# A change to a kernel

A Trainium2 kernel in raw Bass. Each change is traced through the code before it is run; then its result is given, and at the end why.

## The inputs

From the reference program:

~~~python
D_MODEL = 1024
BATCH = 1
SEQ = 512
DEPTH = 2
N_HEADS = 16
HEAD_DIM = D_MODEL // N_HEADS
D_FF = -(-8 * D_MODEL // (3 * 256)) * 256
N_A_LAYERS = DEPTH // 2
N_B_LAYERS = DEPTH - N_A_LAYERS
BLOCK = 128
ROPE_THETA = 10000.0
NORM_EPS = 1e-6
DILATED_BRANCHES = ((128, 1), (512, 4), (2048, 16))
N_A_LAYERS_2 = DEPTH // 2
N_B_LAYERS_2 = DEPTH - N_A_LAYERS_2
HG_HEADS = 8
HG_DIM = D_MODEL // HG_HEADS
HG_CHUNK = 32
SW_Q_HEADS = 16
SW_KV_HEADS = 4
SW_HEAD_DIM = D_MODEL // SW_Q_HEADS
SW_GROUP = SW_Q_HEADS // SW_KV_HEADS
SW_WINDOW = 128
REL_BUCKETS = 32
REL_MAX_DIST = 128
FFN_DIM = 2816
CONV_WIDTH = 3
ALPHA = (2.0 * DEPTH) ** 0.25
BETA = (8.0 * DEPTH) ** -0.25
LN_EPS = 1e-5
RMS_EPS = 1e-6
_drawn_inputs = setup_inputs
def setup_inputs(seed=0):
    out = dict(first_inputs(seed))
    for name, value in second_inputs(seed + 1).items():
        if name != "x":
            out[name + "_2"] = value
    return out
def setup_inputs(seed=0):
    import zlib
    import numpy as np
    out = dict(_drawn_inputs(seed))
    spreads = {}
    factors = {'norm_mix': 3.402,
     'norm_kv': 8.0,
     'norm_ffn': 3.038,
     'norm_final': 2.821,
     'hgrn_lb_logits_2': 4.947,
     'hgrn_gnorm_w_2': 29.438,
     'swa_sinks_2': 31.274,
     'rel_bias_2': 4.545,
     'ffn_conv_b_2': 8.0}
    for name, (base, spread) in spreads.items():
        noise = np.random.default_rng([zlib.crc32(name.encode()), seed]).standard_normal(out[name].shape)
        drawn = base * np.exp(spread * noise) if base else spread * noise
        out[name] = __import__('jax').numpy.asarray(drawn.astype(out[name].dtype))
    for name, factor in factors.items():
        out[name] = (out[name] * factor).astype(out[name].dtype)
    return out
~~~

## The kernel

This version passes the check below. Parts that the changes do not touch are left out, as marked.

~~~python
from contextlib import ExitStack
import numpy as np
import concourse.bass as bass
from concourse import mybir
F32 = mybir.dt.float32
F32R = mybir.dt.float32r
I32 = mybir.dt.int32
ALU = mybir.AluOpType
ACT = mybir.ActivationFunctionType
P = 128
S = 512
D = 1024
KT = D // P
SB = S // P
FF = 2816
FT = FF // P
HEADS = 16
HD = D // HEADS
PAIRS = HEADS // 2
HG = 8
WINDOW = 128
BUCKETS = 32
MAX_DIST = 128
SCALE = float(HD) ** -0.5
# ... lines 25 to 28 left out
SLOTS = 3
SLAB = 1024
LINE = 512
TRI = 1280
Q_AT = {3: 0, 2: 512, 0: 896, 1: 1024}
K_AT = {0: 0, 1: 512, 3: 896, 2: 1024}
# ... lines 35 to 37 left out
KV_SLABS = 4
# ... lines 39 to 49 left out
CONST_COLS = _at
LEVELS = 8
class Phase:
    def __init__(self, name, iters, slots):
        self.name, self.iters, self.slots = name, iters, slots
# ... lines 55 to 58 left out
PHASES = [
# ... lines 60 to 70 left out
    _p.first, _p.seen = _n, list(_seen)
# ... lines 72 to 75 left out
PH = {p.name: p for p in PHASES}
_order = [_s for _p in PHASES for _ in range(_p.iters) for _s in _p.slots]
BACK = [min([n - m for m in range(max(n - 4, 0), n) if _order[m] == _order[n]], default=4) for n in range(TOTAL_SLABS)]
SUM_BANK = [6, 7, 0, 1, 2, 3, 4, 5]
ROWS = ["final", "lnmg0", "lnmb0", "lnfg0", "lnfb0", "lnmg1", "lnmb1", "lnfg1", "lnfb1"]
def following(ph, i, k):
    per = len(ph.slots)
    if k >= per:
        if not isinstance(i, int) or i + 1 < ph.iters:
            return following(ph, i + 1, k - per)
        nxt = PHASES.index(ph) + 1
        if nxt == len(PHASES):
            return None
        return following(PHASES[nxt], 0, k - per)
    slot = ph.slots[k]
    each = ph.slots.count(slot)
    return ph.first + i * per + k, slot, ph.seen[slot] + i * each + ph.slots[:k + 1].count(slot)
def back(ph, i, k):
    n, _, _ = following(ph, i, k)
# ... lines 95 to 97 left out
def program(nc, x_t, weights, vectors, conv, consts, levels, sinks, buckets, onehot, rows_d, out_t):
    with ExitStack() as ctx:
        def sb(name, shape, dt=F32):
            return ctx.enter_context(nc.sbuf_tensor(name, shape, dt))
        def sem(name):
            return ctx.enter_context(nc.semaphore(name))
        lead = (nc.sbuf_base + (-nc.sbuf_base) % 32) % LINE
        hT = sb("hT", [P, KT, S])
        xh = sb("xh", [P, KT, S], F32R)
        xl = sb("xl", [P, KT, S], F32R)
        raw = [sb(f"raw{k}", [P, SLAB]) for k in range(SLOTS)]
        wh = [sb(f"wh{k}", [P, SLAB], F32R) for k in range(SLOTS)]
        wl = [sb(f"wl{k}", [P, SLAB], F32R) for k in range(SLOTS)]
# ... lines 111 to 123 left out
        root, inv, power = (norms[:, k * SB:(k + 1) * SB] for k in (14, 15, 16))
# ... lines 125 to 127 left out
            def __init__(self, stage, at=0):
                self.stage, self.at = stage, at
# ... lines 130 to 139 left out
        ps = ctx.enter_context(nc.psum_tensor("ps", [P, 8, S], F32))
        scratch = nc.dram_tensor("bias_rows", (HEADS, 3 * WINDOW), F32, kind="Internal").ap()
# ... lines 142 to 146 left out
        def w3(t, k):
            return t[:, k * P:(k + 1) * P]
# ... lines 149 to 154 left out
        class Signal:
            def __init__(self, name, adds):
                if name not in signals:
                    signals[name] = [sem(name), 0]
                self.sem, self.before = signals[name]
                signals[name][1] += adds
            def __call__(self, n):
                return self.sem, n + self.before
        raw_ready = [sem(f"raw_ready{k}") for k in range(SLOTS)]
        hi_done, lo_done, w_used = sem("hi_done"), sem("lo_done"), sem("w_used")
        vec_in, consts_in, conv_in = sem("vec_in"), sem("consts_in"), sem("conv_in")
# ... lines 166 to 169 left out
        def fetch(sp, ph, i, k, wait=True):
            n, slot, _ = following(ph, i, k)
            if wait:
                sp.wait_ge(lo_done, n - back(ph, i, k) + 1)
            src = weights[n] if isinstance(n, int) else weights[bass.ds(n, 1)].rearrange("a p c -> (a p) c")
            sp.dma_start(raw[slot][:, :], src).then_inc(raw_ready[slot], 16)
        def split_hi(act, ph, i, k, wait=True):
            f = following(ph, i, k)
            if f is None:
                return
            n, slot, seen = f
            act.wait_ge(raw_ready[slot], seen * 16)
            if wait and not (isinstance(n, int) and n < SLOTS):
                act.wait_ge(w_used, n - back(ph, i, k) + 1)
            act.activation(wh[slot][:, :], raw[slot][:, :], ACT.Copy).then_inc(hi_done, 1)
        def split_lo(dve, ph, i, k):
            f = following(ph, i, k)
            if f is None:
                return
            n, slot, _ = f
            dve.wait_ge(hi_done, n + 1)
            dve.tensor_tensor(wl[slot][:, :], raw[slot][:, :], wh[slot][:, :].bitcast(F32),
                              ALU.subtract).then_inc(lo_done, 1)
        def products(pe, out, w_hi, w_lo, m_hi, m_lo, first, last, **kw):
            pe.matmul(out, w_hi, m_hi, start=first, stop=False, **kw)
            pe.matmul(out, w_hi, m_lo, start=False, stop=False, **kw)
            return pe.matmul(out, w_lo, m_hi, start=False, stop=last, **kw)
        def project(pe, ph, i, k, out, mh, ml, x_ready=None, between=None):
            n, slot, _ = following(ph, i, k)
            pe.wait_ge(lo_done, n + 1)
            for t in range(KT):
                if x_ready is not None:
                    pe.wait_ge(x_ready[0], x_ready[1] + t + 1)
                mm = products(pe, out, w3(wh[slot], t), w3(wl[slot], t), mh[:, t, :], ml[:, t, :],
                              t == 0, t == KT - 1)
                if t == KT - 1:
                    mm.then_inc(w_used, 1)
                elif between is not None:
                    between(t)
            if between is not None:
                between(KT - 1)
        def project_two(pe, ph, outs, r, second_free):
            for t in range(KT):
                pe.wait_ge(r.x_ready, r.tiles + t + 1)
                for k in range(2):
                    n, slot, _ = following(ph, 0, k)
                    if t == 0:
                        pe.wait_ge(lo_done, n + 1)
                        if k == 1 and second_free is not None:
                            pe.wait_ge(*second_free)
                    mm = products(pe, outs[k], w3(wh[slot], t), w3(wl[slot], t), xh[:, t, :], xl[:, t, :],
                                  t == 0, t == KT - 1)
# ... lines 222 to 229 stand in the diff
                self.slabs = len(ph.slots) if ph.iters == 2 else len(ph.slots) // 2
                self.rounds = (self.slabs - 3) // 2 if self.slabs > 4 else 0
            def at(self, half, k):
                return (half, k) if self.ph.iters == 2 else (0, half * self.slabs + k)
            def unit(self, pe, half, k, t, jj):
                _, slot, _ = following(self.ph, *self.at(half, k))
                w = slice((t * 4 + jj) * P, (t * 4 + jj + 1) * P)
                return products(pe, ps[:, SUM_BANK[half * 4 + jj], :], wh[slot][:, w], wl[slot][:, w],
                                self.mh[:, 2 * k + t, :], self.ml[:, 2 * k + t, :], k == 0 and t == 0,
                                k == self.slabs - 1 and t == 1)
            def early_unit(self, pe, k, t, jj=0):
# ... lines 241 to 247 stand in the diff
                        n, _, _ = following(self.ph, *self.at(half, k))
                        pe.wait_ge(lo_done, n + 1)
# ... lines 250 to 258 stand in the diff
                            if last and jj < 3:
                                mm.then_inc(self.tile_sum.sem, 1)
                        mm.then_inc(w_used, 1)
            def tile_done(self, n):
                half, jj = divmod(n - 1, 4)
# ... lines 264 to 266 left out
            def pe(self, pe, ready):
# ... lines 268 to 270 left out
                def slab(half, k, i_expr=None):
                    c = k if i_expr is None else 2 * i_expr + k
                    n = ph.first + half * self.slabs + c
                    slot = ph.slots[k]
                    pe.wait_ge(lo_done, n + 1)
                    for jj in range(4):
                        bank = ps[:, SUM_BANK[half * 4 + jj], :]
                        for t in range(2):
# ... lines 279 to 285 left out
                            first = i_expr is None and k == 0 and t == 0
                            last = i_expr is None and k == self.slabs - 1 and t == 1
# ... lines 288 to 311 left out
            def loop_split(self, split, eng, half, c, k):
                n0, slot, seen0 = following(self.ph, half, k + 2)
# ... lines 314 to 321 left out
            def fetches(self, sp):
# ... lines 323 to 327 left out
                for half in range(2):
                    if self.rounds:
                        with sp.Fori(0, self.rounds) as c:
                            for k in range(2):
                                n0, slot, _ = following(ph, half, k)
                                sp.wait_ge(lo_done, 2 * c + (n0 - 1))
                                src = weights[bass.ds(2 * c + n0, 1)].rearrange("a p c -> (a p) c")
# ... lines 335 to 340 left out
            def __init__(self, n, gains, source):
                self.n, self.gain, self.source = n, gains, source
                self.tiles = n * KT
# ... lines 344 to 382 left out
        narrow_ready, spread_done = Signal("narrow_ready", 0), Signal("spread_done", 0)
        def rms_pe_sums(pe, r, bank):
            pe.wait_ge(r.acc_done, r.tiles + KT)
            for b in range(SB):
                mm = pe.matmul(ps[:, bank, b:b + 1], acc[:, b * P:(b + 1) * P], ones[:, 0:1], start=True, stop=True)
            mm.then_inc(r.sum_done, 1)
        def rms_act_narrow(act, r, bank):
            act.wait_ge(r.sum_done, r.n + 1)
            act.activation(root[:, :], ps[:, bank, 0:SB], ACT.Sqrt, scale=1.0 / D,
                           bias=small[:, 0:1]).then_inc(r.root_done, 1)
# ... lines 393 to 395 left out
        def rms_pe_spread(pe, n, bank):
            pe.wait_ge(narrow_ready.sem, n)
            for b in range(SB):
                mm = pe.matmul(ps[:, bank, b * P:(b + 1) * P], inv[:, b:b + 1].broadcast_to([P, P]), const("ident"),
                               start=True, stop=True)
            mm.then_inc(spread_done.sem, 1)
        def rms_dve_spread(dve, r, n, bank):
            dve.wait_ge(spread_done.sem, n)
            dve.tensor_scalar(rstd[:, :], ps[:, bank, :], 1.0, None, ALU.mult).then_inc(r.rstd_ready, 1)
        def add_half(dve, o, half, scale=None, after=None):
# ... lines 406 to 418 left out
            def __init__(self, o, r, sq):
                self.o, self.r, self.sq = o, r, sq
# ... lines 421 to 724 left out
        def tok_rows(pool, o):
            for dst, name in ((grow, o.g), (brow, o.b)):
                if name is not None:
                    src = bass.AP(tensor=rows_d.tensor, offset=ROWS.index(name) * D, ap=[[0, P], [1, D]])
                    pool.dma_start(dst, src).then_inc(o.rows_in.sem, 16)
        def tok_pool(pool, o, slab):
            pool.wait_ge(*o.turned(KT))
            pool.wait_ge(w_used, slab)
# ... lines 733 to 742 left out
        def tok_last_pool(pool, o):
            pool.wait_ge(*o.rows_in(32))
            for b in range(SB - 1):
                h = tokens(b, 1)
                pool.wait_ge(last_normed, b + 1)
                pool.tensor_tensor(h, h, grow[:, S:D], ALU.mult).then_inc(last_scaled, 1)
                pool.wait_ge(last_scaled, b + 1)
                pool.tensor_tensor(h, h, brow[:, S:D], ALU.add).then_inc(last_final, 1)
        class Heads:
            def __init__(self, kind, ph):
# ... lines 753 to 770 stand in the diff
                    self.x2h, self.x2l = a("x2h", [P, KT, S], F32R), a("x2l", [P, KT, S], F32R)
                    self.x2h_done, self.x2_ready = sem("x2h"), sem("x2")
                    self.cosr, self.sinr = const("cos"), const("sin")
                    self.swap = [a(f"swap{n}", [P, S]) for n in range(2)]
                    self.negm, self.den, self.inv = a("negm", [P, 8]), a("den", [P, 8]), a("inv", [P, 8])
                    self.max_done, self.exp_done = sem("dil_max_done"), sem("dil_exp_done")
                    self.inv_done, self.tables = sem("dil_inv_done"), sem("dil_tables")
# ... lines 778 to 785 stand in the diff
        ROWS_AT = [(3, 0, 4 * P), (2, 4 * P, 3 * P), (0, 7 * P, P), (1, 8 * P, 2 * P)]
        last_shift, last_normed = sem("last_shift"), sem("last_normed")
        last_scaled, last_final = sem("last_scaled"), sem("last_final")
        def flat(b0, b1):
            return ps[:, b0:b1, :].rearrange("p b s -> p (b s)")
# ... lines 791 to 794 left out
        def k_bank(j):
            return 6 if j else 7
        def q_bank(j):
            return 7 if j else 6
        def v_bank(j):
            return (6 if j < PAIRS - 1 else 7) if j else 5
        def vT_bank(j):
            return 6 if 0 < j < PAIRS - 1 else 7
        def k_slab(j):
            return 3 * j + (j == 0)
        def q_slab(j):
            return 3 * j + (j > 0)
        def v_slab(j):
            return 3 * j + 2
        def heads_scores(pe, a, j):
            pe.wait_ge(*a.qs_ready(j + 1))
# ... lines 811 to 818 stand in the diff
                q = slice(i * P, (i + 1) * P)
                for hh in range(2):
                    rows = slice(hh * HD, (hh + 1) * HD)
                    mm = pe.matmul(flat(3 * hh, 3 * hh + 3)[:, at:at + n], a.qs[rows, q], a.ks[rows, 0:n],
                                   start=True, stop=True)
                    if i == 1:
                        mm.then_inc(a.z_done.sem, 1)
        def heads_turn(pe, a, j, hh):
            pe.wait_ge(*a.p_ready(2 * j + hh + 1))
            out = flat(3 * hh, 3 * hh + 3)
            for kb in range(SB):
                for i in range(kb, SB):
                    c, at = Q_AT[i] + kb * P, K_AT[kb] + (i - kb) * P
                    mm = pe.transpose(out[:, at:at + P], a.prob[hh][:, c:c + P], const("ident"))
            mm.then_inc(a.pT_done.sem, 1)
        def heads_values(pe, a, j):
            pe.wait_ge(*a.pt_ready(2 * j + 2))
            pe.wait_ge(*a.v_ready(j + 1))
            if j + 1 < PAIRS:
                pe.wait_ge(*a.qs_ready(j + 2))
            else:
                pe.wait_ge(*a.o_ready(j))
# ... lines 841 to 845 left out
            mm.then_inc(a.pv_done.sem, 1)
        def heads_vT(pe, a, j):
            pe.wait_ge(*a.vs_ready(j + 1))
            bank = vT_bank(j)
# ... lines 850 to 852 left out
        def heads_pe(pe, a, o, kvh, kvl):
            for j in range(PAIRS - 1):
# ... lines 855 to 857 left out
                else:
                    pe.wait_ge(*a.v_ready(j + 1))
                project(pe, a.ph, 0, k_slab(j + 1), ps[:, k_bank(j + 1), :], kvh, kvl)
                if j:
                    pe.wait_ge(*a.o_ready(j))
                else:
                    pe.wait_ge(*a.v_ready(1))
# ... lines 865 to 867 left out
                pe.wait_ge(*a.ks_ready(j + 2))
# ... lines 869 to 878 left out
            pe.wait_ge(*a.o_ready(PAIRS - 1))
# ... lines 880 to 884 left out
            pe.wait_ge(*a.pt_ready(2 * j + 1))
            for t in range(2):
                o.early_unit(pe, 0, t, 2)
            heads_turn(pe, a, j, 1)
            for k, t, jj in ((1, 0, 2), (1, 1, 2), (2, 0, 0)):
                o.early_unit(pe, k, t, jj)
# ... lines 891 to 907 stand in the diff
            project(pe, a.ph, 0, k_slab(0), ps[:, k_bank(0), :], a.x2h, a.x2l, x_ready=(a.x2_ready, 0),
                    between=lambda t: rms_pe_spread(pe, 2, 2) if t == 3 else None)
            project(pe, a.ph, 0, v_slab(0), ps[:, v_bank(0), :], a.x2h, a.x2l)
            heads_pe(pe, a, o_dil, a.x2h, a.x2l)
        def heads_hi(act, a, k):
            split_hi(act, a.ph, 0, k)
        def heads_lo(dve, a, k):
            split_lo(dve, a.ph, 0, k)
        def stick_weights_act(act, a, j, hh):
            act.wait_ge(*a.z_done(2 * j + hh + 1))
            src = flat(3 * hh, 3 * hh + 3)[:, 0:TRI]
            act.activation(a.stay[hh][:, :], src, ACT.Sigmoid, scale=-SCALE).then_inc(a.stay_ready, 1)
            act.activation(a.brk[hh][:, :], src, ACT.Sigmoid, scale=SCALE).then_inc(a.brk_ready, 1)
# ... lines 921 to 927 left out
        def swap_act(act, a, n, which, bank):
            act.wait_ge(a.cos_done, n)
            for c in range(4):
                src = ps[(c ^ 1) * 32:(c ^ 1) * 32 + 32, bank, :]
                m = act.activation(a.swap[which][c * 32:(c + 1) * 32, :], src, ACT.Copy)
            m.then_inc(a.swapped, 1)
        def v_act(act, a, j):
            act.wait_ge(*a.vT_done(j + 1))
            act.activation(a.v[:, :, :, :], ps[:, vT_bank(j), :].rearrange("p (b e d) -> p b e d", b=SB, e=2),
                           ACT.Copy).then_inc(a.v_ready.sem, 1)
# ... lines 938 to 968 stand in the diff
            heads_hi(act, a, 3)
            heads_hi(act, a, 4)
            for j in range(PAIRS):
                if j + 1 < PAIRS:
                    v_act(act, a, j)
# ... lines 974 to 990 left out
        def take(dve, a, j, dst, slab, bank):
            dve.wait_ge(w_used, a.ph.first + slab + 1)
            return dve.tensor_tensor(dst[:, :], ps[:, bank, :], rstd[:, :], ALU.mult)
# ... lines 994 to 1014 left out
        def dil_scale_dve(dve, a, j, hh):
# ... lines 1016 to 1018 left out
            dve.reciprocal(a.inv[:, cs], a.den[:, cs]).then_inc(a.inv_done, 1)
# ... lines 1020 to 1024 left out
        def rope_cos_dve(dve, a, dst, slab, bank):
            dve.wait_ge(w_used, a.ph.first + slab + 1)
            dve.tensor_tensor(dst[:, :], ps[:, bank, :], a.cosr[:, :], ALU.mult).then_inc(a.cos_done, 1)
        def rope_sin_dve(dve, a, n, which, dst, ready):
# ... lines 1029 to 1034 left out
            else:
                dve.scalar_tensor_tensor(out=s[:, :], in0=s[:, :], scalar=SCALE, in1=a.sinr[:, :], op0=ALU.mult,
                                         op1=ALU.mult).then_inc(a.sin_done, 1)
                dve.wait_ge(a.sin_done, n)
                dve.scalar_tensor_tensor(out=dst[:, :], in0=dst[:, :], scalar=SCALE, in1=s[:, :], op0=ALU.mult,
# ... lines 1040 to 1076 stand in the diff
            dve.tensor_tensor(a.sinr[:, :], a.sinr[:, :], rstd[:, :], ALU.mult).then_inc(a.tables, 1)
        def dilated_dve(dve, a):
            dve.wait_ge(a.tables, 2)
            rope_cos_dve(dve, a, a.qs, q_slab(0), q_bank(0))
            rope_cos_dve(dve, a, a.ks, k_slab(0), k_bank(0))
            rope_sin_dve(dve, a, 1, 0, a.qs, a.qs_ready)
            rope_sin_dve(dve, a, 2, 1, a.ks, a.ks_ready)
            take(dve, a, 0, a.vs, v_slab(0), v_bank(0)).then_inc(a.vs_ready.sem, 1)
            heads_lo(dve, a, 3)
            for j in range(PAIRS):
# ... lines 1087 to 1093 left out
                else:
                    take(dve, a, j, a.vs, v_slab(j), v_bank(j)).then_inc(a.vs_ready.sem, 1)
# ... lines 1096 to 1109 left out
        class Window:
            def __init__(self, ph):
# ... lines 1112 to 1137 left out
        def win_scores_pe(pe, a, j):
# ... lines 1139 to 1145 left out
            for i, at, k0, n in W_ROWS:
                q = slice(i * P, (i + 1) * P)
                for part in range(3):
                    for hh in range(2):
                        rows = slice(hh * HD, (hh + 1) * HD)
                        qq = (a.ql if part == 2 else a.qh)[b][rows, q]
                        kk = (a.kl if part == 1 else a.kh)[rows, t, k0:k0 + n]
# ... lines 1153 to 1522 left out
        def halves(ap, m, side):
            return ap.rearrange("p (b e m) -> p b e m", e=2, m=m)[:, :, side, :]
# ... lines 1525 to 1532 left out
        def spread(t, m):
            return t.broadcast_to([P, S // (2 * m), m])
# ... lines 1535 to 1701 left out
        def dve_head(dve, g, i, attn, proj):
# ... lines 1703 to 1740 left out
            if attn:
# ... lines 1742 to 1752 left out
                oh = g.oh[:, at, :].rearrange("p a s -> p (a s)")
                ol = g.ol[:, at, :].rearrange("p a s -> p (a s)")
# ... lines 1755 to 1782 left out
        def hgrn_dve(dve, g):
            lb0, lb1 = (vec[:, VEC_AT[n]:VEC_AT[n] + KT] for n in ("lb0", "lb1"))
            dve.tensor_tensor(lbs[:, 1, :], lb0, lb1, ALU.subtract).then_inc(g.lb_diff, 1)
# ... lines 1786 to 1800 left out
        small_ops, stick_zeroed = sem("small_ops"), sem("stick_zeroed")
        stick = Heads("stick", PH["stick"])
        up0 = Up("up0")
        dil = Heads("dilated", PH["dilated"])
        up1 = Up("up1", residual=True)
        residual = up1.residual
        hg = Hgrn(PH["hgrn"])
# ... lines 1808 to 1816 stand in the diff
        o_up2 = Tok(PH["down2"], up2.ah, up2.al, "layer", "lnfg0", "lnfb0", [7, 6, 0, 1, 2, 3, 4, 5])
        o_win = Tok(PH["window_out"], win.oh, win.ol, "layer", "lnmg1", "lnmb1", [6, 7, 0, 1, 2, 3, 4, 5], (1, 2, 3))
        o_up3 = Tok(PH["down3"], up3.ah, up3.al, "last", "lnfg1", "lnfb1", None)
        for o, before in ((o_hg, o_up1), (o_up2, o_hg), (o_win, o_up2), (o_up3, o_win)):
            o.residual_ready = before.affine(SB)
        r_in = Rms(0, "mix0", None)
# ... lines 1823 to 1825 left out
        table, one_hot, rows = stick.table, stick.one_hot, stick.rows
        up_sq = up0.sq
        bias_rows_ready, bias_written, bias_loaded = sem("bias_rows"), sem("bias_written"), sem("bias_loaded")
        sinks_in, sinks_neg = sem("sinks_in"), sem("sinks_neg")
        @block.sync
        def _(sp):
            fetch(sp, PH["stick"], 0, 0, wait=False)
# ... lines 1833 to 1841 stand in the diff
                fetch(sp, PH["stick"], 0, k)
            for o, up in ((o_stick, "up0"), (o_up0, "dilated"), (o_dil, "up1"), (o_up1, "hgrn"),
                          (o_hg, "up2"), (o_up2, "window"), (o_win, "up3"), (o_up3, None)):
                o.fetches(sp)
# ... lines 1846 to 1856 left out
            for b in range(SB):
                for half in range(2):
                    if half == 1 and b < SB - 1:
                        sp.wait_ge(last_final, b + 1)
                    else:
                        sp.wait_ge(*o_up3.final(b + half + 1))
                    sp.dma_start(out_t[b * P:(b + 1) * P, half * S:(half + 1) * S],
                                 tokens(b, half)).then_inc(out_done, 16)
            sp.wait_ge(out_done, 16 * 2 * SB)
        @block.gpsimd
        def _(pool):
# ... lines 1868 to 1871 left out
            pool.memset(stick.diag[:, :], 0.0).then_inc(stick.diag_made, 1)
# ... lines 1873 to 1905 left out
        def _(pe):
            pe.wait_ge(ones_made, 4)
            stick_pe(pe, stick, r_in)
            o_stick.pe(pe, lambda e, last: e.wait_ge(*stick.o_ready(PAIRS)))
            up_pe(pe, up0, r_ffn0, lambda: rms_pe(pe, r_ffn0, 5))
            o_up0.pe(pe, lambda e, last: e.wait_ge(*up0.a_ready(FT if last else FT - 2)))
            dilated_pe(pe, dil, r_mix1)
            o_dil.pe(pe, lambda e, last: e.wait_ge(*dil.o_ready(PAIRS)))
            up_pe(pe, up1, r_ffn1, lambda: rms_pe(pe, r_ffn1, 5))
            tok_pe(pe, o_up1, lambda e, last: e.wait_ge(*up1.a_ready(FT if last else FT - 2)))
            hgrn_pe(pe, hg, o_up1)
            tok_pe(pe, o_hg, lambda e, last: e.wait_ge(hg.o_ready, HG))
            up_pe(pe, up2, o_hg, None)
            tok_pe(pe, o_up2, lambda e, last: e.wait_ge(*up2.a_ready(FT if last else FT - 2)))
            window_pe(pe, win, o_up2)
            tok_pe(pe, o_win, lambda e, last: e.wait_ge(win.o_ready, PAIRS))
            up_pe(pe, up3, o_win, None)
            tok_pe(pe, o_up3, lambda e, last: e.wait_ge(*up3.a_ready(FT if last else FT - 2)))
        @block.scalar
        def _(act):
            act.wait_ge(ones_made, 4)
            act.activation(tiny[:, 0:1], tiny[:, 0:1], ACT.Copy)
            split_hi(act, PH["stick"], 0, 0, wait=False)
# ... lines 1929 to 1944 stand in the diff
            act.wait_ge(bias_written, 16)
            Out_then_rms(o_stick, r_ffn0, up_sq).act(act)
            split_hi(act, up0.start, 0, 2)
            rms_act_root(act, r_ffn0, 5, D, 0)
            up_act(act, up0)
            Out_then_rms(o_up0, r_mix1, up_sq).act(act)
            for j in range(KT):
                if j == 0:
                    act.wait_ge(*o_up0.tile_done(KT))
                act.activation(dil.x2h[:, j, :], hT[:, j, :], ACT.Copy, scale=gain("kv", j)).then_inc(dil.x2h_done, 1)
# ... lines 1955 to 1972 left out
        def _(dve):
            dve.wait_ge(ones_made, 4)
            split_lo(dve, PH["stick"], 0, 0)
            dve.wait_ge(vec_in, 16)
# ... lines 1977 to 1991 stand in the diff
            split_lo(dve, up0.start, 0, 2)
            rms_dve_rstd(dve, r_ffn0)
            dve.wait_ge(r_ffn0.rstd_ready, r_ffn0.n + 1)
            up_dve(dve, up0)
            Out_then_rms(o_up0, r_mix1, up_sq).dve(dve)
            dve.wait_ge(r_mix1.acc_done, r_mix1.tiles + KT)
            for j in range(KT):
                dve.wait_ge(dil.x2h_done, j + 1)
                dve.scalar_tensor_tensor(out=dil.x2l[:, j, :], in0=hT[:, j, :], scalar=gain("kv", j),
                                         in1=dil.x2h[:, j, :].bitcast(F32), op0=ALU.mult,
                                         op1=ALU.subtract).then_inc(dil.x2_ready, 1)
                if j == 3:
                    rms_dve_narrow(dve, r_mix1)
                if j == 5:
                    rms_dve_spread(dve, r_mix1, 2, 2)
                    dve.wait_ge(r_mix1.rstd_ready, r_mix1.n + 1)
# ... lines 2008 to 2013 left out
            dve.wait_ge(r_ffn1.rstd_ready, r_ffn1.n + 1)
# ... lines 2015 to 2025 left out
def constants():
    q = np.arange(P)
    table = np.zeros((P, CONST_COLS), np.float32)
    def put(name, a):
        at, w = CONST_AT[name]
# ... lines 2031 to 2058 left out
def kernel(x, norm_mix, w_qkv_a, w_o_a, norm_kv, w_kv, w_q_b, w_o_b, norm_ffn, w_gate, w_up, w_down, norm_final,
# ... lines 2060 to 2064 left out
    def host(a):
        return np.ascontiguousarray(a)
    def columns(w):
        w = host(w)
        return w.reshape(KT, P, w.shape[1] // P, P).transpose(2, 1, 0, 3).reshape(-1, P, SLAB)
    def halves(w):
        w = host(w)
        return w.reshape(w.shape[0] // (2 * P), 2, P, 2, S).transpose(3, 0, 2, 1, 4).reshape(-1, P, SLAB)
    def interleave(*parts):
        return np.stack(parts, axis=1).reshape(-1, P, SLAB)
    def pairwise(q, k, v):
        slabs = interleave(k, q, v)
        slabs[[0, 1]] = slabs[[1, 0]]
        return slabs
    def wide(w):
        return host(w).reshape(2, 4, P, 4 * HD).transpose(0, 2, 1, 3).reshape(-1, P, SLAB)
    paired = np.concatenate([np.arange(h * HD, (h + 1) * HD) for pair in PAIR_HEADS for h in pair])
    qkv, kv = host(w_qkv_a)[0], host(w_kv)
    hin = host(hgrn_w_in_2)[0]
# ... lines 2084 to 2090 stand in the diff
        interleave(columns(hin[:, D:2 * D]), columns(hin[:, :D]), columns(hin[:, 2 * D:3 * D]), columns(hin[:, 3 * D:])),
        halves(host(hgrn_w_out_2)[0]),
        interleave(columns(fin[0][:, :FF]), columns(fin[0][:, FF:])), halves(host(ffn_w_out_2)[0]),
        columns(skv[:, :4 * HD]), wide(skv[:, 4 * HD:]), columns(host(swa_w_q_2)[0][:, paired]),
# ... lines 2095 to 2128 left out
~~~

## The check

Each version is built for the chip and then run in the instruction-level simulator with its race detector on. The run must end, and the outputs must be finite and agree with the reference within bounds. A version can fail by a data race, a semaphore race, a deadlock, NaN or inf, wrong values, a read of memory that it has not written, or a refusal by the build. The simulator fills memory that was never written with NaN and refuses most reads of bytes that still belong to an earlier tile. The race detector takes semaphore waits and drains, with what follows from them, as order. Queue order serves between TensorE's matmuls and transposes, except in the row-tile case below; on another engine it does not order a compute instruction's write after an earlier compute instruction's read, whatever the distance. It also counts as data races, when nothing orders them, two engines on one PSUM bank and 32-partition quadrant, reads included; two matmuls from different row tiles of one tiling mode into one bank and quadrant; and two Pool instructions in which different Q7 cores both read or both write the same 16 partitions, the cores being counted from each operand's start partition. A wait on an engine's compute instruction covers its earlier compute instructions. Most reads of SBUF or PSUM bytes last written under another tensor's name are refused, padding included.

## Change 1, to the kernel above

~~~diff
--- before.py
+++ after.py
@@ -222,8 +222,8 @@
                     if t == KT - 1:
                         mm.then_inc(w_used, 1)
         class Out:
-            def __init__(self, ph, mh, ml, early=False):
-                self.ph, self.mh, self.ml, self.early = ph, mh, ml, early
+            def __init__(self, ph, mh, ml, early=False, late=None):
+                self.ph, self.mh, self.ml, self.early, self.late = ph, mh, ml, early, late
                 self.ahead = 3 if early else 2
                 self.tile_sum = Signal("tile_sum", KT - 2)
                 self.h_ready = Signal("h_ready", KT)
@@ -241,7 +241,9 @@
                 if t == 0:
                     n, _, _ = following(self.ph, *self.at(0, k))
                     pe.wait_ge(lo_done, n + 1)
-                self.unit(pe, 0, k, t, jj)
+                mm = self.unit(pe, 0, k, t, jj)
+                if self.late[k] == [] and (t, jj) == (1, 3):
+                    mm.then_inc(w_used, 1)
             def short_pe(self, pe, ready):
                 for half in range(2):
                     for k in range(self.slabs):
@@ -250,9 +252,11 @@
                         last = k == self.slabs - 1
                         tiles = [0, 1, 2, 3]
                         if half == 0 and not last:
-                            tiles = [3, 1]
+                            tiles = self.late[k]
+                            if not tiles:
+                                continue
                         for jj in tiles:
-                            if half == 0 and k == 0 and jj == 1:
+                            if half == 0 and (jj == 1 and k == 0 or last and jj == 0):
                                 ready(pe, True)
                             for t in range(2):
                                 mm = self.unit(pe, half, k, t, jj)
@@ -753,18 +757,22 @@
                 self.kind, self.ph = kind, ph
                 a = Arena(kind)
                 self.oh, self.ol = a("oh", [P, KT, S], F32R), a("ol", [P, KT, S], F32R)
-                self.qs, self.ks, self.vs = a("qs", [P, S]), a("ks", [P, S]), a("vs", [P, S])
-                self.v = a("v", [P, SB, 2, HD])
+                self.qs, self.ks = a("qs", [P, S]), a("ks", [P, S])
+                if kind == "stick":
+                    self.v = a("v", [P, SB, D])
+                else:
+                    self.vs = a("vs", [P, S])
+                    self.v = a("v", [P, SB, 2, HD])
                 self.prob = [a(f"p{hh}", [P, TRI]) for hh in range(2)]
                 self.pt = [a(f"pt{hh}", [P, TRI]) for hh in range(2)]
                 if kind == "stick":
                     self.stay = [a(f"stay{hh}", [P, TRI]) for hh in range(2)]
                     self.brk = [a(f"brk{hh}", [P, TRI]) for hh in range(2)]
                     self.left, self.diag = [a(f"left{hh}", [P, TRI]) for hh in range(2)], a("diag", [P, S])
-                    self.sq = a("sq", [P, 2, S])
+                    self.sq = self.pt[0][:, 0:2 * S].rearrange("p (b s) -> p b s", b=2)
                     self.one_hot = cst[:, CONST_COLS:CONST_COLS + 3 * WINDOW]
                     self.table = cst[:, CONST_COLS + 3 * WINDOW:CONST_COLS + 3 * WINDOW + HEADS]
-                    self.rows = a("rows", [P, 3 * WINDOW])
+                    self.rows = self.pt[1][:, 0:3 * WINDOW]
                     self.stay_ready, self.brk_ready = sem("stick_stay_ready"), sem("stick_brk_ready")
                     self.scan_done, self.diag_made = sem("stick_scan_done"), sem("stick_diag_made")
                 else:
@@ -778,8 +786,12 @@
                     self.cos_done, self.swapped = sem("dil_cos_done"), sem("dil_swapped")
                     self.sin_done = sem("dil_sin_done")
                 self.qs_ready, self.ks_ready = Signal("pair_qs_ready", PAIRS), Signal("pair_ks_ready", PAIRS)
-                self.vs_ready, self.vT_done = Signal("pair_vs_ready", PAIRS), Signal("pair_vT_done", PAIRS)
-                self.v_ready, self.z_done = Signal("pair_v_ready", PAIRS), Signal("pair_z_done", HEADS)
+                if kind == "stick":
+                    self.v_ready = sem("stick_v_ready")
+                else:
+                    self.vs_ready, self.vT_done = Signal("pair_vs_ready", PAIRS), Signal("pair_vT_done", PAIRS)
+                    self.v_ready = Signal("pair_v_ready", PAIRS)
+                self.z_done = Signal("pair_z_done", HEADS)
                 self.p_ready, self.pT_done = Signal("pair_p_ready", HEADS), Signal("pair_pT_done", HEADS)
                 self.pt_ready, self.pv_done = Signal("pair_pt_ready", HEADS), Signal("pair_pv_done", PAIRS)
                 self.oh_ready, self.o_ready = Signal("pair_oh_ready", PAIRS), Signal("pair_o_ready", PAIRS)
@@ -811,8 +823,6 @@
             pe.wait_ge(*a.ks_ready(j + 1))
             if j:
                 pe.wait_ge(*a.pt_ready(2 * j))
-            elif a.kind == "stick":
-                pe.wait_ge(bias_rows_ready, 1)
             for i, at, n in ROWS_AT:
                 if j == 0 and i == 1:
                     pe.wait_ge(*a.vs_ready(1))
@@ -891,17 +901,119 @@
             heads_values(pe, a, j)
             for k, t, jj in ((2, 1, 0), (2, 0, 2), (2, 1, 2)):
                 o.early_unit(pe, k, t, jj)
+        V_SLABS = 8
+        def sk_slab(j):
+            return V_SLABS + 2 * j
+        def sq_slab(j):
+            return V_SLABS + 2 * j + 1
+        def stick_v_pe(pe, a, r, group, after):
+            for kk in range(4):
+                n, slot, _ = following(a.ph, 0, 4 * group + kk)
+                pe.wait_ge(lo_done, n + 1)
+                for t in range(2):
+                    if group == 0:
+                        pe.wait_ge(r.x_ready, r.tiles + 2 * kk + t + 1)
+                    w = slice(t * S, (t + 1) * S)
+                    for b in range(SB):
+                        at = slice(b * P, (b + 1) * P)
+                        mm = products(pe, ps[:, 4 * group + b, :], xh[:, 2 * kk + t, at], xl[:, 2 * kk + t, at],
+                                      wh[slot][:, w], wl[slot][:, w], kk == 0 and t == 0, kk == 3 and t == 1)
+                    if t == 1:
+                        mm.then_inc(w_used, 1)
+                    if (kk, t) in after:
+                        after[kk, t]()
+        def stick_project(pe, a, slab, bank, tiles):
+            n, slot, _ = following(a.ph, 0, slab)
+            if tiles[0] == 0:
+                pe.wait_ge(lo_done, n + 1)
+            for t in tiles:
+                mm = products(pe, ps[:, bank, :], w3(wh[slot], t), w3(wl[slot], t), xh[:, t, :], xl[:, t, :],
+                              t == 0, t == KT - 1)
+            if tiles[-1] == KT - 1:
+                mm.then_inc(w_used, 1)
+        def stick_scores(pe, a, j):
+            pe.wait_ge(*a.qs_ready(j + 1))
+            pe.wait_ge(*a.ks_ready(j + 1))
+            if j:
+                pe.wait_ge(*a.pt_ready(2 * j))
+            else:
+                pe.wait_ge(a.v_ready, 2 * SB)
+            for i, at, n in ROWS_AT:
+                q = slice(i * P, (i + 1) * P)
+                for hh in range(2):
+                    rows = slice(hh * HD, (hh + 1) * HD)
+                    mm = pe.matmul(flat(3 * hh, 3 * hh + 3)[:, at:at + n], a.qs[rows, q], a.ks[rows, 0:n],
+                                   start=True, stop=True)
+                    if i == 1:
+                        mm.then_inc(a.z_done.sem, 1)
+        def key_bank(j):
+            return 7 - j % 2
+        def query_bank(j):
+            return 6 + j % 2
+        def value_bank(j):
+            return key_bank(j + 1) if j < PAIRS - 1 else 2
+        def stick_values(pe, a, j):
+            pe.wait_ge(*a.pt_ready(2 * j + 2))
+            for kb in range(SB):
+                at, n = K_AT[kb], (SB - kb) * P
+                for hh in range(2):
+                    mm = pe.matmul(ps[hh * HD:(hh + 1) * HD, value_bank(j), kb * P:S],
+                                   a.v[:, kb, j * P + hh * HD:j * P + (hh + 1) * HD],
+                                   a.pt[hh][:, at:at + n], start=kb == 0, stop=kb == SB - 1, skip_group_check=True)
+            mm.then_inc(a.pv_done.sem, 1)
         def stick_pe(pe, a, r):
-            project_two(pe, a.ph, [ps[:, 6, :], ps[:, 7, :]], r, None)
-            pe.wait_ge(sinks_in, 32)
-            pe.wait_ge(sinks_neg, 1)
-            pe.matmul(ps[0:HEADS, 4, 0:3 * WINDOW], table[0:BUCKETS + 1, :], one_hot[0:BUCKETS + 1, :],
-                      start=True, stop=True).then_inc(small_ops, 1)
-            rms_pe_sums(pe, r, 3)
-            pe.wait_ge(consts_in, 16)
-            project(pe, a.ph, 0, v_slab(0), ps[:, v_bank(0), :], xh, xl,
-                    between=lambda t: rms_pe_spread(pe, 1, 2) if t == 2 else None)
-            heads_pe(pe, a, o_stick, xh, xl)
+            def bias_rows():
+                pe.wait_ge(sinks_in, 32)
+                pe.wait_ge(sinks_neg, 1)
+                pe.matmul(ps[0:HEADS, 4, 0:3 * WINDOW], table[0:BUCKETS + 1, :], one_hot[0:BUCKETS + 1, :],
+                          start=True, stop=True).then_inc(small_ops, 1)
+            def spread():
+                pe.wait_ge(consts_in, 16)
+                rms_pe_spread(pe, 1, 6)
+            stick_v_pe(pe, a, r, 0, {(1, 1): bias_rows, (2, 1): lambda: rms_pe_sums(pe, r, 7), (3, 0): spread})
+            pe.wait_ge(bias_rows_ready, 1)
+            pe.wait_ge(r.rstd_ready, r.n + 1)
+            stick_v_pe(pe, a, r, 1, {})
+            pe.wait_ge(a.v_ready, SB)
+            stick_project(pe, a, sk_slab(0), 0, range(KT))
+            stick_project(pe, a, sq_slab(0), 1, range(KT))
+            pe.wait_ge(a.v_ready, 2 * SB)
+            stick_project(pe, a, sk_slab(1), key_bank(1), range(0, 2))
+            for j in range(PAIRS - 1):
+                stick_scores(pe, a, j)
+                stick_project(pe, a, sk_slab(j + 1), key_bank(j + 1), range(2, KT))
+                if j:
+                    pe.wait_ge(*a.o_ready(j))
+                stick_project(pe, a, sq_slab(j + 1), query_bank(j + 1), range(KT))
+                heads_turn(pe, a, j, 0)
+                heads_turn(pe, a, j, 1)
+                pe.wait_ge(*a.qs_ready(j + 2))
+                if j + 2 < PAIRS:
+                    stick_project(pe, a, sk_slab(j + 2), key_bank(j + 2), range(0, 2))
+                else:
+                    o_stick.early_unit(pe, 0, 0, 1)
+                    o_stick.early_unit(pe, 0, 1, 1)
+                pe.wait_ge(*a.ks_ready(j + 2))
+                stick_values(pe, a, j)
+            j = PAIRS - 1
+            stick_scores(pe, a, j)
+            for k, t, jj in ((1, 0, 1), (1, 1, 1), (2, 0, 1), (2, 1, 1)):
+                o_stick.early_unit(pe, k, t, jj)
+            pe.wait_ge(*a.o_ready(j))
+            for k, t, jj in ((0, 0, 0), (0, 1, 0), (1, 0, 0), (1, 1, 0)):
+                o_stick.early_unit(pe, k, t, jj)
+            heads_turn(pe, a, j, 0)
+            for k, t, jj in ((2, 0, 0), (2, 1, 0)):
+                o_stick.early_unit(pe, k, t, jj)
+            pe.wait_ge(*a.pt_ready(2 * j + 1))
+            for k, t, jj in ((0, 0, 2), (0, 1, 2)):
+                o_stick.early_unit(pe, k, t, jj)
+            heads_turn(pe, a, j, 1)
+            for k, t, jj in ((0, 0, 3), (0, 1, 3)):
+                o_stick.early_unit(pe, k, t, jj)
+            stick_values(pe, a, j)
+            for k, t, jj in ((1, 0, 2), (1, 1, 2), (2, 0, 2), (2, 1, 2)):
+                o_stick.early_unit(pe, k, t, jj)
         def dilated_pe(pe, a, r):
             project(pe, a.ph, 0, q_slab(0), ps[:, q_bank(0), :], xh, xl, x_ready=(r.x_ready, r.tiles))
             rms_pe_sums(pe, r, 3)
@@ -938,31 +1050,35 @@
         def pt_act(act, a, j, hh):
             act.wait_ge(*a.pT_done(2 * j + hh + 1))
             act.activation(a.pt[hh][:, :], flat(3 * hh, 3 * hh + 3)[:, 0:TRI], ACT.Copy).then_inc(a.pt_ready.sem, 1)
+        def stick_v_act(act, a, group):
+            act.wait_ge(w_used, a.ph.first + 4 * group + 4)
+            for b in range(SB):
+                act.activation(a.v[:, b, group * S:(group + 1) * S], ps[:, 4 * group + b, :], ACT.Copy,
+                               scale=inv[:, b:b + 1]).then_inc(a.v_ready, 1)
         def stick_act(act, a):
-            heads_hi(act, a, 3)
-            heads_hi(act, a, 4)
+            heads_hi(act, a, 5)
+            heads_hi(act, a, 6)
+            act.wait_ge(narrow_ready.sem, 1)
+            stick_v_act(act, a, 0)
+            for n in range(7, 11):
+                heads_hi(act, a, n)
+            stick_v_act(act, a, 1)
+            heads_hi(act, a, 11)
+            heads_hi(act, a, 12)
             act.wait_ge(consts_in, 16)
             act.wait_ge(a.diag_made, 1)
             act.activation(a.diag[:, S - P:S], const("ident"), ACT.Copy).then_inc(a.diag_made, 1)
             act.wait_ge(stick_zeroed, 1)
+            act.wait_ge(bias_written, 16)
             for j in range(PAIRS):
-                if j + 1 < PAIRS:
-                    v_act(act, a, j)
                 stick_weights_act(act, a, j, 0)
                 stick_weights_act(act, a, j, 1)
-                heads_hi(act, a, 3 * j + 5)
-                if j == PAIRS - 2:
-                    heads_hi(act, a, 3 * j + 6)
-                if j + 1 < PAIRS:
-                    if j < PAIRS - 2:
-                        heads_hi(act, a, 3 * j + 6)
-                    pt_act(act, a, j, 0)
-                    pt_act(act, a, j, 1)
-                    heads_hi(act, a, 3 * j + 7)
-                else:
-                    pt_act(act, a, j, 0)
-                    v_act(act, a, j)
-                    pt_act(act, a, j, 1)
+                if j < PAIRS - 1:
+                    heads_hi(act, a, 13 + 2 * j)
+                pt_act(act, a, j, 0)
+                pt_act(act, a, j, 1)
+                if j < PAIRS - 1:
+                    heads_hi(act, a, 14 + 2 * j)
         def dilated_act(act, a):
             swap_act(act, a, 1, 0, q_bank(0))
             swap_act(act, a, 2, 1, k_bank(0))
@@ -1040,37 +1156,29 @@
                                          op1=ALU.add).then_inc(ready.sem, 1)
         def heads_out_dve(dve, a, j):
             dve.wait_ge(*a.pv_done(j + 1))
-            src = ps[:, 7, :]
+            src = ps[:, value_bank(j) if a.kind == "stick" else 7, :]
             dve.tensor_scalar(a.oh[:, j, :], src, 1.0, None, ALU.mult).then_inc(a.oh_ready.sem, 1)
             dve.wait_ge(*a.oh_ready(j + 1))
             dve.tensor_tensor(a.ol[:, j, :], src, a.oh[:, j, :].bitcast(F32), ALU.subtract).then_inc(a.o_ready.sem, 1)
         def stick_dve(dve, a):
-            take(dve, a, 0, a.qs, q_slab(0), q_bank(0)).then_inc(a.qs_ready.sem, 1)
-            take(dve, a, 0, a.ks, k_slab(0), k_bank(0)).then_inc(a.ks_ready.sem, 1)
-            take(dve, a, 0, a.vs, v_slab(0), v_bank(0)).then_inc(a.vs_ready.sem, 1)
-            heads_lo(dve, a, 3)
-            heads_lo(dve, a, 4)
+            for n in range(6, 11):
+                heads_lo(dve, a, n)
+            take(dve, a, 0, a.ks, sk_slab(0), 0).then_inc(a.ks_ready.sem, 1)
+            heads_lo(dve, a, 11)
+            take(dve, a, 0, a.qs, sq_slab(0), 1).then_inc(a.qs_ready.sem, 1)
             dve.wait_ge(a.diag_made, 2)
             dve.wait_ge(stick_zeroed, 1)
             for j in range(PAIRS):
                 if j:
                     heads_out_dve(dve, a, j - 1)
+                heads_lo(dve, a, 12 + 2 * j)
                 stick_weights_dve(dve, a, j, 0)
                 if j + 1 < PAIRS:
-                    take(dve, a, j + 1, a.ks, k_slab(j + 1), k_bank(j + 1)).then_inc(a.ks_ready.sem, 1)
-                else:
-                    take(dve, a, j, a.vs, v_slab(j), v_bank(j)).then_inc(a.vs_ready.sem, 1)
+                    take(dve, a, j + 1, a.ks, sk_slab(j + 1), key_bank(j + 1)).then_inc(a.ks_ready.sem, 1)
                 stick_weights_dve(dve, a, j, 1)
-                heads_lo(dve, a, 3 * j + 5)
-                if j == PAIRS - 2:
-                    heads_lo(dve, a, 3 * j + 6)
                 if j + 1 < PAIRS:
-                    take(dve, a, j + 1, a.qs, q_slab(j + 1), q_bank(j + 1)).then_inc(a.qs_ready.sem, 1)
-                    if j < PAIRS - 2:
-                        heads_lo(dve, a, 3 * j + 6)
-                    if j + 2 < PAIRS:
-                        take(dve, a, j + 1, a.vs, v_slab(j + 1), v_bank(j + 1)).then_inc(a.vs_ready.sem, 1)
-                    heads_lo(dve, a, 3 * j + 7)
+                    heads_lo(dve, a, 13 + 2 * j)
+                    take(dve, a, j + 1, a.qs, sq_slab(j + 1), query_bank(j + 1)).then_inc(a.qs_ready.sem, 1)
             heads_out_dve(dve, a, PAIRS - 1)
         def rope_tables(dve, a):
             dve.tensor_tensor(a.cosr[:, :], a.cosr[:, :], rstd[:, :], ALU.mult).then_inc(a.tables, 1)
@@ -1808,9 +1916,9 @@
         up2 = Up("up2", 0)
         win = Window(PH["window"])
         up3 = Up("up3", 1)
-        o_stick = Out(PH["stick_out"], stick.oh, stick.ol, True)
+        o_stick = Out(PH["stick_out"], stick.oh, stick.ol, True, [[], [3], [3]])
         o_up0 = Out(PH["down0"], up0.ah, up0.al)
-        o_dil = Out(PH["dilated_out"], dil.oh, dil.ol, True)
+        o_dil = Out(PH["dilated_out"], dil.oh, dil.ol, True, [[3, 1], [3, 1], [3, 1]])
         o_up1 = Tok(PH["down1"], up1.ah, up1.al, "rms", "final", None, [6, 7, 0, 1, 2, 3, 4, 5])
         o_hg = Tok(PH["hgrn_out"], hg.oh, hg.ol, "layer", "lnmg0", "lnmb0", [6, 7, 2, 3, 0, 1, 4, 5], (2, 3, 0, 1),
                    [6, 7, 2, 3, 0, 1, 4, 5])
@@ -1833,9 +1941,10 @@
             sp.dma_start(vec[:, :], vectors).then_inc(vec_in, 16)
             for j in range(KT):
                 sp.dma_start(hT[:, j, :], x_t[j * P:(j + 1) * P, :]).then_inc(x_in[j], 16)
-                if j == 0:
+                if j == 2:
                     fetch(sp, PH["stick"], 0, 1, wait=False)
-            fetch(sp, PH["stick"], 0, 2, wait=False)
+                if j == 5:
+                    fetch(sp, PH["stick"], 0, 2, wait=False)
             sp.dma_start(cst[:, 0:CONST_COLS], consts).then_inc(consts_in, 16)
             sp.dma_start(cvt[:, :, :, :], conv).then_inc(conv_in, 16)
             for k in range(3, 3 * PAIRS):
@@ -1929,16 +2038,16 @@
             act.wait_ge(vec_in, 16)
             for j in range(KT):
                 rms_act_x(act, r_in, [j])
-                if j == 0:
-                    split_hi(act, PH["stick"], 0, 1, wait=False)
-                else:
+                if j:
                     rms_act_sq(act, r_in, stick.sq, [j - 1])
-                if j == 5:
-                    split_hi(act, PH["stick"], 0, 2, wait=False)
+                if j in (2, 5):
+                    split_hi(act, PH["stick"], 0, 1 + j // 4, wait=False)
             rms_act_sq(act, r_in, stick.sq, [KT - 1])
+            split_hi(act, PH["stick"], 0, 3)
             act.wait_ge(small_ops, 1)
             act.activation(rows[0:HEADS, :], ps[0:HEADS, 4, 0:3 * WINDOW], ACT.Copy).then_inc(bias_rows_ready, 1)
-            rms_act_narrow(act, r_in, 3)
+            split_hi(act, PH["stick"], 0, 4)
+            rms_act_narrow(act, r_in, 7)
             act.wait_ge(bias_rows_ready, 1)
             act.dma_start(scratch, rows[0:HEADS, :]).then_inc(bias_written, 16)
             stick_act(act, stick)
@@ -1977,15 +2086,16 @@
             for j in range(KT):
                 h_wait(dve, None, j)
                 rms_dve_x(dve, r_in, j)
-                if j == 0:
-                    split_lo(dve, PH["stick"], 0, 1)
-                else:
+                if j:
                     rms_dve_acc(dve, r_in, stick.sq, [j - 1])
-                if j == 5:
-                    split_lo(dve, PH["stick"], 0, 2)
+                if j in (2, 5):
+                    split_lo(dve, PH["stick"], 0, 1 + j // 4)
             rms_dve_acc(dve, r_in, stick.sq, [KT - 1])
+            split_lo(dve, PH["stick"], 0, 3)
+            split_lo(dve, PH["stick"], 0, 4)
             rms_dve_narrow(dve, r_in)
-            rms_dve_spread(dve, r_in, 1, 2)
+            split_lo(dve, PH["stick"], 0, 5)
+            rms_dve_spread(dve, r_in, 1, 6)
             dve.wait_ge(r_in.rstd_ready, r_in.n + 1)
             stick_dve(dve, stick)
             Out_then_rms(o_stick, r_ffn0, up_sq).dve(dve)
@@ -2084,7 +2194,7 @@
     skv = host(shared_w_kv_2)
     fin = host(ffn_w_in_2)
     stream = [
-        pairwise(columns(qkv[:, :D]), columns(qkv[:, D:2 * D]), columns(qkv[:, 2 * D:])), halves(host(w_o_a)[0]),
+        halves(qkv[:, 2 * D:]), interleave(columns(qkv[:, D:2 * D]), columns(qkv[:, :D])), halves(host(w_o_a)[0]),
         interleave(columns(host(w_gate)[0]), columns(host(w_up)[0])), halves(host(w_down)[0]),
         pairwise(columns(host(w_q_b)[0]), columns(kv[:, :D]), columns(kv[:, D:])), halves(host(w_o_b)[0]),
         interleave(columns(host(w_gate)[1]), columns(host(w_up)[1])), halves(host(w_down)[1]),
~~~

### Trace

**1. Hunks in order.**
- `Out.__init__` gains `late`.
- `early_unit` bumps `w_used` at (t,jj)=(1,3) when `late[k]==[]`.
- `short_pe` takes tiles from `late[k]`, skips empty lists, and also calls `ready` at last slab, jj 0.
- `Heads`: stick `v` becomes [P,SB,D]; `vs` goes; `sq` aliases `pt[0]`, `rows` aliases `pt[1]`.
- Stick `v_ready` becomes a plain semaphore.
- `heads_scores` loses the `bias_rows_ready` wait.
- New stick TensorE program: V in banks 0-3 and 4-7, K/Q in banks 0,1 then 6/7, values in `value_bank`.
- `stick_act`, `stick_dve`: new split order, `stick_v_act`.
- `late` lists; fetch order; ScalarE and VectorE preludes (rms banks 7, 6); host slab order.

**2. Slab counts.** `halves(v)` gives 8 slabs, K/Q interleave 16: 24, equal to `range(3, 3 * PAIRS)`. ScalarE hi splits: 0; j=2→1, j=5→2; 3..12; 13+2j, 14+2j for j≤6 up to 26. VectorE lo splits: 0..11, then 12+2j (j≤7), 13+2j (j≤6): in order up to 26, matching `ahead = 3`. `w_used`: slabs 0..7, K0=8, Q0=9, K(j+1), Q(j+1) in order through 23; slab 24 at (0,1,3); 25 and 26 in `short_pe` with tiles [3]. The increments stay in slab order. The slot list of the phase is left out; a reuse distance of 3 is used below, from `SLOTS = 3`.

**3. Prelude: can it deadlock?** TensorE after (1,1) runs `bias_rows`, after slabs 0,1 are released. ScalarE hi3 needs `w_used` 1 and fetch 3 (`lo_done` 1): met. It then waits `small_ops`, does hi4 (`w_used` 2), and `rms_act_narrow` needs `sum_done`, issued after (2,1). `acc_done` comes before VectorE's lo3. Lo5 needs hi5, needing `w_used` 3, given at (2,1). Spread at (3,0) needs `narrow_ready`, raised before lo5. `rstd_ready` follows lo5 and the spread. ScalarE hi6 needs `w_used` 4, given at (3,1) before the `rstd_ready` wait. Hi7 needs `w_used` 5, hi10 needs 8, and VectorE supplies lo6..10 in turn. No cycle appears.

**4. Group 1 over banks 4, 6, 7.** Bank 4 was read by the rows copy: `pe.wait_ge(bias_rows_ready, 1)`. Bank 6 was read by `rms_dve_spread`: `pe.wait_ge(r.rstd_ready, r.n + 1)`. Bank 7 was read by `rms_act_narrow`; `root_done` leads to `narrow_ready`, which TensorE waits on in `rms_pe_spread`. The body of `rms_dve_narrow` is left out. `stick_v_act` reads `inv` after `act.wait_ge(narrow_ready.sem, 1)`, and banks 0-3 after `w_used` 4, the last matmul of kk=3.

**5. V layout.** Slab (half,kk) holds rows 2kk+t at columns t·S; output is tokens × 512 columns, scaled per partition by `inv[:, b]`, the token's inverse norm. `stick_values` reads `v[:, kb, j*128+hh*64...]`: keys on partitions, the right head. Operands are F32R, output one bank of 512.

**6. K0/Q0 in banks 0,1.** Written after `v_ready` ≥ 4. K1 starts in `key_bank(1)` = 6 after `v_ready` ≥ 8. `stick_scores` j=0 writes banks 0-5 after `qs_ready(1)`, `ks_ready(1)` and `v_ready` 8, so both takes and all V copies are done.

**7. Loop banks.** j=0: K1 bank 6, Q1 bank 7, K2 start in bank 7 after `qs_ready(2)`, values in bank 6 after `ks_ready(2)`. j=1: K2 finishes in 7; Q2 goes to bank 6, holding values 0, after `o_ready(1)`; K3 starts in 6 after `qs_ready(3)`; values in 7 after `ks_ready(3)`. j=6: K7 bank 6, Q7 bank 7, early units jj=1 into `SUM_BANK[1]` = 7 after `qs_ready(8)`, values 6 in bank 6. Open K groups share a bank with no other group. Do the takes overwrite `ks` before scores read it? The take waits `w_used` for a slab that ends after those scores on TensorE, so no.

**8. Loop deadlock?** K(j+2) start needs lo(12+2j), which VectorE issues at the top of trip j. At j=0, hi12 needs `w_used` 10 (Q0): met. For trip j, hi(12+2j) is the end of ScalarE trip j-1, needing `w_used` 10+2j, i.e. Q(j) done: met in TensorE trip j-1. Lo(13+2j) needs hi(13+2j), needing K(j+1) complete, which follows scores j without waiting on VectorE. Q(j+1) needs `o_ready(j)`, at the top of VectorE trip j after `pv_done(j)`; values j-1 needed `ks_ready(j+1)` from trip j-1. At j=7, early k=2 needs lo26, which follows `heads_out_dve(6)` and hi26 (`w_used` 24, Q7): met.

**9. Early units' inputs.** At j=6, k=0 reads `oh` 0,1. At j=7, k=1,2 read `oh` 2..5, covered by `o_ready(6)` waited in trip 6. Bank 6 (jj=0) is taken after `o_ready(7)`. Unit table: jj0, jj1, jj2 all of k=0..2 early; jj3 k=0 early, k=1,2 late. `start` comes first in each bank. The last slab reads `oh` 7 after `ready` at jj=0.

**10. Bank 0 (jj=2).** Written after `pt_ready(15)`: ScalarE has copied banks 0-2. Any VectorE reads of head 14's scores precede `p_ready`, waited by `heads_turn`. Bank 1 (jj=3) is covered by the same wait. Values 7 go to bank 2 after `pt_ready(16)`.

**11. Bank 2 and half 1.** `SUM_BANK[4]` = 2; half 1 writes it after `ready` = `o_ready(8)`, so `heads_out_dve(7)` has finished reading. `o_dil` keeps [3,1] and gains only a repeat wait.

**12. Aliases.** `sq` in `pt[0]`: last read by `rms_dve_acc`, ordered through `acc_done` → TensorE → `pT_done` → `pt_act`. `rows` in `pt[1]`: read by the scratch DMA; `act.wait_ge(bias_written, 16)` precedes every `pt_act`. Both are views of the same tensor, so the name matches. `stick_zeroed` still gates both engines; what Pool zeroes lies in omitted lines. `table`, `one_hot` are unaffected.

**13. `pt` rewrite against values.** `pt_act(j+1)` waits `pT_done`, which follows values j on TensorE. MATMULs complete in program order, as the Trainium skill page "PSUM — Partial Sum Buffer" states. Values for hh=0,1 are column tiles on disjoint partitions.

**14. Space.** Removed: `vs` 2048, old `v` 2048, `sq` 4096, `rows` 1536 = 9728 bytes; added 16384: growth 6656 bytes per partition. The dilated arena carries `x2h`, `x2l` (32 KiB) against stick's stay/brk/left/diag (32 KiB); the arena limit is left out, so the total cannot be formed.

**15. Removed waits.** `bias_rows_ready` moved to step 4's place. `vs_ready`, `vT_done`, `v_ready` Signals now start at 0 for dilated, since stick neither adds nor increments them. `xh` reads in group 0 wait `x_ready` per tile; `ident` waits `consts_in`.

**16. Weighing.** No printed line shows a fault. The riskiest new access is the write into bank 6 or 7 for Q(j+1) over the previous values, closed by `pe.wait_ge(*a.o_ready(j))`, followed by `pt[1]` over `rows`, closed by `bias_written`. The arena growth is the open item. The forecast is a pass.

Verdict before the run: it passes the check (chance of passing: 70 in 100).

### Result

The version passed the check.

## Why change 1 passed

A near version failed with a data race:

~~~text
PsumBankConflict: PSUM bank conflict (core 0): DVE READ(ps) and the earlier PE WRITE(ps) both use PSUM bank 2, partitions 0-31, and nothing orders them: the earlier instruction is PE instruction #350 and engine DVE is only synchronized with PE instructions through #343.
Prior Instruction I-1527 :  PE Matmult out=[dt.float32@ps_set+1024:[[4096, 128], [1, 256]]] in=[dt.float32@stick_ks_53_set:[[512, 64], [1, 256]], dt.float32@stick_qs_52_set+128:[[512, 64], [1, 128]]] start_tensor_calc=True stop_tensor_calc=True tile_size=(64, 128) tile_position=(0, 0)  update:S[pair_z_done]++1
[cut]
~~~

From that version to this one (the hunks that bear on the fault; one other is left out):

~~~diff
--- before.py
+++ after.py
@@ -947,19 +947,18 @@
                     if i == 1:
                         mm.then_inc(a.z_done.sem, 1)
+        def key_bank(j):
+            return 7 - j % 2
+        def query_bank(j):
+            return 6 + j % 2
+        def value_bank(j):
+            return key_bank(j + 1) if j < PAIRS - 1 else 2
         def stick_values(pe, a, j):
             pe.wait_ge(*a.pt_ready(2 * j + 2))
-            if j:
-                pe.wait_ge(*a.o_ready(j))
             for kb in range(SB):
-                for side in range(2):
-                    c0, c1 = max(kb * P, side * 2 * P), (side + 1) * 2 * P
-                    if c0 >= c1:
-                        continue
-                    at = K_AT[kb] + c0 - kb * P
-                    for hh in range(2):
-                        mm = pe.matmul(ps[hh * HD:(hh + 1) * HD, 2 + 3 * side, 2 * P + c0 % (2 * P):S],
-                                       a.v[:, kb, j * P + hh * HD:j * P + (hh + 1) * HD],
-                                       a.pt[hh][:, at:at + c1 - c0], start=kb == 0, stop=kb == 2 * side + 1,
-                                       skip_group_check=True)
+                at, n = K_AT[kb], (SB - kb) * P
+                for hh in range(2):
+                    mm = pe.matmul(ps[hh * HD:(hh + 1) * HD, value_bank(j), kb * P:S],
+                                   a.v[:, kb, j * P + hh * HD:j * P + (hh + 1) * HD],
+                                   a.pt[hh][:, at:at + n], start=kb == 0, stop=kb == SB - 1, skip_group_check=True)
             mm.then_inc(a.pv_done.sem, 1)
         def stick_pe(pe, a, r):
@@ -980,24 +979,30 @@
             stick_project(pe, a, sq_slab(0), 1, range(KT))
             pe.wait_ge(a.v_ready, 2 * SB)
-            stick_project(pe, a, sk_slab(1), 6, range(0, 2))
+            stick_project(pe, a, sk_slab(1), key_bank(1), range(0, 2))
             for j in range(PAIRS - 1):
                 stick_scores(pe, a, j)
-                stick_project(pe, a, sk_slab(j + 1), 6, range(2, KT))
-                stick_project(pe, a, sq_slab(j + 1), 7, range(KT))
+                stick_project(pe, a, sk_slab(j + 1), key_bank(j + 1), range(2, KT))
+                if j:
+                    pe.wait_ge(*a.o_ready(j))
+                stick_project(pe, a, sq_slab(j + 1), query_bank(j + 1), range(KT))
                 heads_turn(pe, a, j, 0)
                 heads_turn(pe, a, j, 1)
+                pe.wait_ge(*a.qs_ready(j + 2))
+                if j + 2 < PAIRS:
+                    stick_project(pe, a, sk_slab(j + 2), key_bank(j + 2), range(0, 2))
+                else:
+                    o_stick.early_unit(pe, 0, 0, 1)
+                    o_stick.early_unit(pe, 0, 1, 1)
                 pe.wait_ge(*a.ks_ready(j + 2))
-                if j + 2 < PAIRS:
-                    stick_project(pe, a, sk_slab(j + 2), 6, range(0, 2))
-                else:
-                    o_stick.early_unit(pe, 0, 0)
-                    o_stick.early_unit(pe, 0, 1)
                 stick_values(pe, a, j)
             j = PAIRS - 1
             stick_scores(pe, a, j)
-            for k, t, jj in ((1, 0, 0), (1, 1, 0), (2, 0, 0), (2, 1, 0), (0, 0, 1), (0, 1, 1), (1, 0, 1), (1, 1, 1)):
+            for k, t, jj in ((1, 0, 1), (1, 1, 1), (2, 0, 1), (2, 1, 1)):
+                o_stick.early_unit(pe, k, t, jj)
+            pe.wait_ge(*a.o_ready(j))
+            for k, t, jj in ((0, 0, 0), (0, 1, 0), (1, 0, 0), (1, 1, 0)):
                 o_stick.early_unit(pe, k, t, jj)
             heads_turn(pe, a, j, 0)
-            for k, t, jj in ((2, 0, 1), (2, 1, 1)):
+            for k, t, jj in ((2, 0, 0), (2, 1, 0)):
                 o_stick.early_unit(pe, k, t, jj)
             pe.wait_ge(*a.pt_ready(2 * j + 1))
@@ -1152,13 +1157,8 @@
         def heads_out_dve(dve, a, j):
             dve.wait_ge(*a.pv_done(j + 1))
-            oh, ol = a.oh[:, j, :], a.ol[:, j, :]
-            if a.kind == "stick":
-                src = ps[:, 2:6:3, 2 * P:S]
-                oh, ol = (x.rearrange("p (b s) -> p b s", b=2) for x in (oh, ol))
-            else:
-                src = ps[:, 7, :]
-            dve.tensor_scalar(oh, src, 1.0, None, ALU.mult).then_inc(a.oh_ready.sem, 1)
+            src = ps[:, value_bank(j) if a.kind == "stick" else 7, :]
+            dve.tensor_scalar(a.oh[:, j, :], src, 1.0, None, ALU.mult).then_inc(a.oh_ready.sem, 1)
             dve.wait_ge(*a.oh_ready(j + 1))
-            dve.tensor_tensor(ol, src, oh.bitcast(F32), ALU.subtract).then_inc(a.o_ready.sem, 1)
+            dve.tensor_tensor(a.ol[:, j, :], src, a.oh[:, j, :].bitcast(F32), ALU.subtract).then_inc(a.o_ready.sem, 1)
         def stick_dve(dve, a):
             for n in range(6, 11):
~~~

The weak place is the bank that holds pair j's values while `heads_out_dve` reads it.

The near version wrote them to `ps[..., 2 + 3 * side, ...]` and read `ps[:, 2:6:3, 2 * P:S]`, the spare columns of banks 2 and 5. I-1527 is the next pair's scores: offset 1024 with 256 columns is the `ROWS_AT` entry `(1, 8 * P, 2 * P)` at hh=0, in bank 2. It is the seventh scores matmul, which fits #350 against #343. Counting TensorE instructions from 1 through the printed program gives 192 for V, 9 for the bias rows, sums and spread, 48 for K0 and Q0, 6 + 18 for K1, 8 scores, 24 for Q1, 20 transposes, 6 for the start of K2 and 12 values matmuls: 343. So #343 is the `pv_done` matmul of pair 0, and #350 belongs to the scores of pair 1.

The reader's line is cut from the message, but the count identifies it: a VectorE read of bank 2 ordered only through the `pv_done` matmul is `heads_out_dve`, whose only wait on TensorE is `pv_done`. `stick_scores` has no `o_ready` wait, and the one in `stick_values` guarded only the next values write.

The rule is stated in the Trainium skill page "PSUM — Partial Sum Buffer", and the message agrees: two engines on one bank and quadrant collide even on disjoint columns.

The passing `stick_scores` is unchanged. It is protected by `value_bank(j)` = `key_bank(j + 1)`, bank 6 or 7, outside the score banks 0-5. The unfinished K projection uses the other of those two banks. The next writer of the value bank, Q, follows `pe.wait_ge(*a.o_ready(j))`; bank 6 after pair 6 has the same wait. Removing that wait: not run. Only the last pair uses bank 2, and no scores follow it.

The trace in hindsight. Step 7 decided it: values go to banks 6 and 7, and Q2 writes bank 6 only after `o_ready(1)`. Steps 9 and 11 close the last two pairs. The trace never asked outright whether the next scores touch the bank being read; that follows from steps 6 and 7.

Resting on left-out lines:
- Steps 3 and 8: the reuse distance of 3, assumed in step 2.
- Step 4: the body of `rms_dve_narrow`.
- Step 10: any VectorE reads before `p_ready`.
- Step 12: what `stick_zeroed` covers.
- Step 14: the arena limit.

The result shows that the 6656 bytes of growth fit, and that none of these produced a race or deadlock in the simulator; the chip was not run.

To carry over. When a change moves a matmul output to another PSUM bank, list every TensorE write into that bank, any columns, until the VectorE or ScalarE reader signals, and find the wait before each. Spare columns of a bank that the next trip writes are no protection.
